# A change to a kernel

A Trainium2 kernel in raw Bass. Each change is traced through the code before it is run; then its result is given, and at the end why.

## The inputs

From the reference program:

~~~python
D_MODEL = 1024
BATCH = 1
SEQ = 512
DEPTH = 1
CHUNK = 64
N_HEADS_A = 4
HEAD_DIM_A = 64
WIDTH_A = N_HEADS_A * 2 * HEAD_DIM_A
Q_BLOCK = 128
N_HEADS_B = 8
HEAD_DIM_B = 64
WIDTH_B = N_HEADS_B * HEAD_DIM_B
N_PREV_CHUNKS = 8
REL_CLIP = 128
IN_COLS = 3 * WIDTH_A + 3 * WIDTH_B + 2 * D_MODEL
N_EXPERTS = 32
TOP_K = 4
D_FF = 1024
SWIGLU_ALPHA = 1.702
SWIGLU_LIMIT = 7.0
EXPERT_BLOCK = 128
DEEPNORM_ALPHA = (2 * DEPTH) ** 0.25
DEEPNORM_BETA = (8 * DEPTH) ** -0.25
LN_EPS = 1e-5
HEAD_DIM = D_MODEL // 16
NSA_HEADS = 6
NSA_KV_GROUPS = 2
NSA_HPG = NSA_HEADS // NSA_KV_GROUPS
CMP_BLOCK = 32
CMP_STRIDE = 16
CMP_HIDDEN = 2 * HEAD_DIM
SLC_BLOCK = 64
SLC_TOPN = 16
WINDOW = 512
NSA_QBLOCK = 64
FORCE_BONUS = 1000.0
NEG_BIG = -1e30
LB_FLOOR = 1e-30
SB_HEADS = 4
SB_QBLOCK = 128
HG_HEADS = 6
HG_KDIM = HEAD_DIM
HG_VDIM = HEAD_DIM
HG_CHUNK = 64
NUM_BUCKETS = 32
MAX_DISTANCE = 128
D_NSA = NSA_HEADS * HEAD_DIM
D_KV = NSA_KV_GROUPS * HEAD_DIM
D_SB = SB_HEADS * HEAD_DIM
def setup_inputs(seed=0):
    out = dict(first_inputs(seed))
    for name, value in second_inputs(seed + 1).items():
        if name != "x":
            out[name + "_2"] = value
    return out
def setup_inputs(seed=0):
    import zlib
    import numpy as np
    out = dict(_drawn_inputs(seed))
    spreads = {}
    factors = {'b_gate': 8.0,
     'lambda_q1': 24.477,
     'lambda_k1': 3.869,
     'lambda_q2': 4.906,
     'lambda_k2': 6.718,
     'subln_w': 5.452,
     'rel_bias': 8.0,
     'w_branch_b': 3.459,
     'b_router': 8.0,
     'b_exp_in': 8.0,
     'b_exp_out': 8.0,
     'cmp_pos_2': 8.0,
     'w_ck1_2': 5.547,
     'w_ck2_2': 5.529,
     'hg_norm_w_2': 5.943,
     'rel_bias_2': 5.089,
     'ln_b_2': 2.667}
    for name, (base, spread) in spreads.items():
        noise = np.random.default_rng([zlib.crc32(name.encode()), seed]).standard_normal(out[name].shape)
        drawn = base * np.exp(spread * noise) if base else spread * noise
        out[name] = jnp.asarray(drawn.astype(out[name].dtype))
    for name, factor in factors.items():
        out[name] = (out[name] * factor).astype(out[name].dtype)
    return out
~~~

## The kernel

This version passes the check below. Parts that the changes do not touch are left out, as marked.

~~~python
import concourse.bass as bass
from concourse import mybir
from contextlib import ExitStack
F32 = mybir.dt.float32
BF16 = mybir.dt.bfloat16
F32R = mybir.dt.float32r
I32 = mybir.dt.int32
U32 = mybir.dt.uint32
ALU = mybir.AluOpType
ACT = mybir.ActivationFunctionType
AX = mybir.AxisListType
ds = bass.ds
P = 128
D = 1024
S = 512
NT = S // P
NK = D // P
# ... lines 18 to 24 left out
NE, TOPK, FF = 32, 4, 1024
BLOCK = 128
MAX_BLOCKS = 48
SLOTS = S * TOPK
LIMIT, SWI = 7.0, 1.702
LOG_FLOOR = -69.07755278982137
C_ID, C_GT, C_LT, C_ONE, C_IOTA, C_DIST, C_P, C_END = 0, 128, 256, 384, 512, 640, 1152, 1160
# ... lines 32 to 37 left out
def column_tiles(w, first, width=P):
# ... lines 39 to 42 left out
def overlaid(nc, stack, name, shape):
    whole = stack.enter_context(nc.sbuf_tensor(name, shape, F32))
    size = 4
    for n in shape[1:]:
        size *= n
    return whole, nc.alloc_sbuf_tensor_at(name + "_lower", shape, F32R, offset=nc.sbuf_base - size)
# ... lines 49 to 56 left out
    def sb(self, name, shape, dt=F32):
        return self.stack.enter_context(self.nc.sbuf_tensor(f"{self.name}_{name}", shape, dt))
    def overlaid(self, name, shape):
        return overlaid(self.nc, self.stack, f"{self.name}_{name}", shape)
    def sem(self, name):
        if self.spent is None:
            return self.stack.enter_context(self.nc.semaphore(f"{self.name}_{name}"))
        self.spent.append(self.nc.alloc_semaphore(f"{self.name}_{name}"))
        return self.spent[-1]
# ... lines 66 to 70 left out
        self.done = {n: 0 for n in names}
# ... lines 72 to 74 left out
        for name, count in counts.items():
# ... lines 76 to 80 left out
    def __init__(self, hi, lo, whole=None):
        self.hi, self.lo, self.whole = hi, lo, whole
# ... lines 83 to 85 left out
    nc.tensor.matmul(out, lhs.hi, rhs.hi, start=start, stop=False)
    nc.tensor.matmul(out, lhs.hi, rhs.lo, start=False, stop=False)
    return nc.tensor.matmul(out, lhs.lo, rhs.hi, start=False, stop=stop)
# ... lines 89 to 98 left out
        self.nc, self.k, self.A, self.alibi = nc, k, A, alibi
# ... lines 100 to 264 left out
    b.update((name, k.attention[name]) for name in ATTENTION_SEMS)
# ... lines 266 to 269 left out
    at = b["tiles_done"] + u * N
# ... lines 271 to 277 left out
        for piece in between[max(0, t - BETWEEN_LAG) * per_step:max(0, t + 1 - BETWEEN_LAG) * per_step]:
# ... lines 279 to 292 left out
            if it["first"] and (n == 0 or items.tiles[n - 1]["i"] != it["i"]):
# ... lines 294 to 303 left out
    at = b["tiles_done"] + u * N
# ... lines 305 to 322 left out
                nc.vector.scalar_tensor_tensor(out=e, in0=it["bias"](u), scalar=0.1 * NEG, in1=e,
                                               op0=ALU.is_gt, op1=ALU.mult)
# ... lines 325 to 336 left out
    at = b["tiles_done"] + u * N
# ... lines 338 to 366 left out
def heads_stage(nc, name, k, units, load, projections, items, values, place, copy_out, keys=None):
    with Stage(nc, name) as st:
        raw, upper = st.sb("raw", [P, projections, NK, P]), st.sb("upper", [P, projections, NK, P], F32R)
        lower = st.sb("lower", [P, projections, NK, P], F32R)
        w = Split(upper, lower)
        b = attention_buffers(k, st)
        w_in, w_hi, w_split, projected, evacuated, v_hi, v_lo, v_ps, v_sb, zeroed = (k.units[x] for x in UNIT_SEMS)
        w_hi0 = k.units.done["w_split"]
        loads = 16 * k.loads_per_unit
# ... lines 376 to 378 left out
        PIECES = [(n, c) for n in range(projections) for c in range(NK)]
# ... lines 380 to 489 left out
        def load(sp, u, raw):
            return [sp.dma_start(raw[:, n, :, :], column_tiles(w, first + u * P))
                    for n, first in enumerate((first_q, first_k))]
# ... lines 493 to 495 left out
        heads_stage(nc, name, k, 4, load, 2, Items(tiles), v, dict(q=q), copy_out, keys=kt[:, :])
HEADS_SEMS = ("ready", "transposed", "sum_ready", "std_ready", "weight_in", "weight_ready", "tile_out")
# ... lines 498 to 502 left out
        ready, transposed, sum_ready, std_ready, weight_in, weight_ready, tile_out = (
            k.heads[x] for x in HEADS_SEMS)
# ... lines 505 to 569 left out
def merge_stage(nc, k, A, oa_t, ob_t, m_t):
# ... lines 571 to 573 left out
    with Stage(nc, "merge") as st:
        raw1, lower1 = st.overlaid("raw", [P, 24, P])
        raw, lower = [k.ahead_tiles[:, 0:24, :], raw1[:, :, :]], [k.ahead_lower_tiles[:, 0:24, :], lower1[:, :, :]]
        upper = [st.sb(f"upper{p}", [P, 24, P], F32R)[:, :, :] for p in range(2)]
# ... lines 578 to 581 left out
        gates, merged, tmp = st.sem("gates"), st.sem("merged"), st.sb("tmp", [P, S])
        w_hi, w_lo = st.sem("w_hi"), st.sem("w_lo")
# ... lines 584 to 628 left out
        def _(act):
# ... lines 630 to 636 left out
            with act.Fori(0, NK // 2) as q:
                for p in range(2):
                    f = q * 2 + p
                    act.wait_ge(merged, f + 1)
                    for g in range(2):
                        act.wait_ge(gates_ps, f * 2 + g + 1)
                        nc.scalar.activation(sig[:, g, :], k.bank[g][:, :], ACT.Sigmoid, bias=bcol[:, g:g + 1])\
                            .then_inc(gates, 1)
# ... lines 645 to 648 left out
        def _(dve):
# ... lines 650 to 653 left out
            with dve.Fori(0, NK) as f:
                dve.wait_ge(branches_ps, f + 1)
                dve.wait_ge(gates, f * 2 + 3)
# ... lines 657 to 663 left out
OUTPUT_SEMS = ("w0_in", "w1_in", "m_hi", "m_lo", "w_hi", "w_lo", "product", "added")
def output_stage(nc, name, k, w_dram, m_t, m_lower, x):
    o = k.output.done["w0_in"]
    with Stage(nc, name) as st:
        raw1, lower1 = st.overlaid("w", [P, NK, 512])
        raws = [k.ahead[:, :, :], raw1[:, :, :]]
        w = [Split(k.x_parts.lo, k.ahead_lower[:, :, :]), Split(st.sb("upper", [P, NK, 512], F32R)[:, :, :],
                                                                lower1[:, :, :])]
        m = Split(k.x_parts.hi, m_lower)
        w0_in, w1_in, m_hi, m_lo, w_hi, w_lo, product, added = (k.output[n] for n in OUTPUT_SEMS)
# ... lines 674 to 679 left out
        def _(act):
            for c in range(2):
                act.wait_ge(*loaded[c])
                for t in range(NK):
                    if c == 0:
                        nc.scalar.copy(m.hi[:, t, :], m_t[:, t, :]).then_inc(m_hi, 1)
                    nc.scalar.copy(w[c].hi[:, t, :], raws[c][:, t, :]).then_inc(w_hi, 1)
        @block.gpsimd
        def _(pool):
            for c in range(2):
                for t in range(NK):
                    pool.wait_ge(w_hi, 2 * NK * o + NK * c + t + 1)
                    split_lower(nc.gpsimd, raws[c][:, t, :], w[c].hi[:, t, :], w[c].lo[:, t, :]).then_inc(w_lo, 1)
        @block.tensor
        def _(pe):
            for c in range(2):
                for i in range(NT):
# ... lines 697 to 699 left out
                    for t in range(NK):
                        if n == 0:
                            pe.wait_ge(m_lo, NK * o + t + 1)
                        if i == 0:
                            pe.wait_ge(w_lo, 2 * NK * o + NK * c + t + 1)
# ... lines 705 to 708 left out
        def _(dve):
            for t in range(NK):
                dve.wait_ge(m_hi, NK * o + t + 1)
                split_lower(nc.vector, m_t[:, t, :], m.hi[:, t, :], m.lo[:, t, :]).then_inc(m_lo, 1)
            for c in range(2):
                for i in range(NT):
                    n = c * NT + i
                    xs = x[:, i, 512 * c:512 * c + 512]
                    dve.wait_ge(product, 2 * NT * o + n + 1)
                    nc.vector.scalar_tensor_tensor(out=xs, in0=xs, scalar=ALPHA, in1=k.bank[n % 4][:, :],
                                                   op0=ALU.mult, op1=ALU.add).then_inc(added, 1)
# ... lines 720 to 732 stand in the diff
        logits, top, idx = st.sb("logits", [P, NT, NE]), st.sb("top", [P, NT, 8]), st.sb("idx", [P, NT, 8], U32)
        idxf, nmax, wsum = st.sb("idxf", [P, NT, 8]), st.sb("nmax", [P, NT]), st.sb("wsum", [P, NT])
        pick = st.sb("pick", [P, NT, TOPK, NE])
        chosen = st.sb("chosen", [P, NT, NE])
        counts, nb, ends = st.sb("counts", [P, NE]), st.sb("nb", [P, NE]), st.sb("ends", [P, NE])
# ... lines 738 to 744 left out
        before = st.sb("before", [P, MAX_BLOCKS, NE])
        slots, token, row, isnone = (st.sb(n, [P, MAX_BLOCKS]) for n in ("slots", "token", "row", "isnone"))
        token_i = st.sb("token_i", [P, MAX_BLOCKS], I32)
        w_in, logits_ps = st.sem("w_in"), st.sem("logits_ps")
        exped, chosen_ready, counted = (st.sem(n) for n in ("exped", "chosen_ready", "counted"))
        slot_ready, hot, listed = st.sem("slot_ready"), st.sem("hot"), st.sem("listed")
        top_ready, wr_split, s0 = st.sem("top_ready"), k.split["lo_ready"], k.split.done["lo_ready"]
        wr_hi = st.sb("wr_hi", [P, NK, NE], F32R)
# ... lines 753 to 759 stand in the diff
            sp.dma_start(wr[:, :, :], A["w_router"][0].rearrange("(k p) n -> p k n", p=P)).then_inc(w_in, 16)
            sp.dma_start(br[:, :], row_broadcast(A["b_router"][0])).then_inc(w_in, 16)
            for g in range(3):
# ... lines 763 to 772 stand in the diff
                           allow_small_or_imprecise_dtypes=True).then_inc(slot_ready, 1)
            for g in range(2):
                pool.wait_ge(bias_hi, g + 1)
                nc.gpsimd.tensor_tensor(full[:, :], full[:, :], hi[:, :], ALU.subtract)
# ... lines 777 to 816 left out
        def _(dve):
# ... lines 818 to 820 left out
            split_lower(nc.vector, wr[:, :, :], wr_hi[:, :, :], wr_parts.lo).then_inc(wr_split, 1)
# ... lines 822 to 843 left out
            nc.vector.reciprocal(wsum[:, :], wsum[:, :])
            dve.drain()
            nc.vector.tensor_tensor(r.weight[:, :, :], r.weight[:, :, :],
                                    wsum[:, :].unsqueeze(2).to_broadcast([P, NT, TOPK]), ALU.mult)
# ... lines 848 to 854 stand in the diff
                                               op0=ALU.is_gt, op1=ALU.add)
                dve.drain()
            nc.vector.tensor_tensor_scan(ends[:, :], nb[:, :], zero[:, :], 0.0, ALU.add, ALU.add)
            dve.drain()
            nc.vector.tensor_tensor(starts[:, :], ends[:, :], nb[:, :], ALU.subtract)
            nc.vector.tensor_tensor(before[:, :, :],
                                    k.const[:, C_IOTA:C_IOTA + MAX_BLOCKS].unsqueeze(2).to_broadcast([P, MAX_BLOCKS, NE]),
                                    ends[:, :].unsqueeze(1).to_broadcast([P, MAX_BLOCKS, NE]), ALU.is_ge)
            dve.drain()
# ... lines 864 to 872 stand in the diff
            nc.vector.tensor_tensor(picked[:, :, :, :], pick[:, :, :, :],
                                    dest[:, :, :].unsqueeze(2).to_broadcast([P, NT, TOPK, NE]), ALU.mult)
            dve.drain()
            nc.vector.tensor_reduce(destk[:, :], picked[:, :, :, :].rearrange("p i c e -> p (i c) e"), AX.X, ALU.add)
# ... lines 877 to 902 left out
            nc.vector.tensor_scalar(r.token[:, 0:MAX_BLOCKS].bitcast(I32), token_i[:, :], 2, None, ALU.arith_shift_right)
            nc.vector.memset(r.token[:, MAX_BLOCKS:MAX_BLOCKS + 2], 0)
    k.split.counted(lo_ready=1)
# ... lines 906 to 912 stand in the diff
                                  for n in range(4))
        sel = [st.sb(f"sel{p}", [96, P], BF16) for p in range(2)]
        g2, u2, sg2, a2 = ([st.sb(f"{n}{half}", [P, 512]) for half in range(2)] for n in ("g", "u", "sg", "a"))
        y = st.sb("y", [P, D])
# ... lines 917 to 952 stand in the diff
                nc.gpsimd.tensor_copy(tok[:, p:p + 1], r.token[:, ds(j, 1)])
                pool.drain()
# ... lines 955 to 1116 stand in the diff
        first_added = st.sem("first_added")
        y_in = [st.sem(f"y{i}_in") for i in range(NT)]
        rows = k.y_slots[0:SLOTS, :].rearrange("(i p c) n -> i p c n", p=P, c=TOPK)
        block = st.block()
# ... lines 1121 to 1142 left out
def nsa_keys_stage(nc, k, A, n, scratch):
# ... lines 1144 to 1146 left out
    with Stage(nc, "nsakv") as st:
# ... lines 1148 to 1161 left out
        w_in, pos_in, table_in = k.split["w_in"], st.sem("pos_in"), st.sem("table_in")
        c1_in = [st.sem("ck1_in"), st.sem("cv1_in")]
        hi_ready, lo_ready = k.split["hi_ready"], k.split["lo_ready"]
        projected, evacuated, blocks = k.split["projected"], k.split["copied"], st.sem("blocks")
        hid_ps, arg_ready, tanh_ready, hid_ready = (st.sem(x) for x in ("hid_ps", "arg_ready", "tanh_ready", "hid_ready"))
        cmp_ps, nat_ps = st.sem("cmp_ps"), st.sem("nat_ps")
# ... lines 1168 to 1210 left out
        def _(pe):
# ... lines 1212 to 1223 left out
            for c in range(2):
                pe.wait_ge(c1_in[c], (64, 32)[c])
                pe.wait_ge(blocks, c + 1)
                for g, bank in enumerate((2, 3)):
                    rows, cols = slice(HD * g, HD * g + HD), slice(c * N_CMP, (c + 1) * N_CMP)
# ... lines 1229 to 1273 left out
    k.split.counted(hi_ready=5, lo_ready=5, projected=4, w_in=48, copied=4)
def nsa_attention_stage(nc, k, A, n, out):
    w2 = A["w_in_2"][0]
    with Stage(nc, "nsa_heads") as st:
        q = [st.sb(f"q{g}", [P, S]) for g in range(2)]
        tiles = []
        for i in range(NT):
            for g in range(2):
                for br in range(3):
                    keys = N_CMP if br == 0 else (i + 1) * P
                    kt = (n.kc_t, n.ks_t, n.kw_t)[br]
                    if br == 0:
                        first = BW - 481 - P * i
                        cols = slice(first, first + 16 * (N_CMP - 1) + 1, 16)
                    else:
                        cols = slice((NT - 1 - i) * P, S)
# ... lines 1290 to 1295 left out
                    tiles.append(dict(
                        i=i, keys=keys, q=q[g][:, i * P:(i + 1) * P], kt=kt[:, 0:keys],
                        bias=lambda u, g=g, cols=cols: n.table[:, ds(u + 3 * g, 1), cols]
                            .rearrange("p o n -> p (o n)"),
                        v=value, out=(HD * g, HD), first=br == 0, last=br == 2, masked=br == 0 and i == 0,
                        scale=lambda u, i=i, c=9 * g + br: n.gates[:, i, ds(u * 3 + c, 1)]))
        out4 = out.rearrange("p i (g d) -> p i g d", g=2)
        def load(sp, u, raw):
            return [sp.dma_start(raw[:, 0, :, HD * g:HD * g + HD], column_tiles(w2, Q2 + 192 * g + u * HD, HD))
                    for g in range(2)]
# ... lines 1306 to 1312 left out
def stick_breaking_stage(nc, k, A, out_t):
# ... lines 1314 to 1318 left out
    with Stage(nc, "sb") as st:
# ... lines 1320 to 1324 left out
        ex, ls, rest = ([st.sb(f"{x}{p}", [P, W]) for p in range(2)] for x in ("ex", "ls", "rest"))
        w_in, hi_ready, lo_ready = k.split["w_in"], k.split["hi_ready"], k.split["lo_ready"]
        projected, q_sb, v_sb = k.split["projected"], k.split["copied"], st.sem("v_sb")
        z_ps, z_read, log_ready, rest_ready = (st.sem(x) for x in ("z_ps", "z_read", "log_ready", "rest_ready"))
        between, sum_ready, a_exp, a_ready, o_ps, o_sb = (st.sem(x) for x in (
# ... lines 1330 to 1466 left out
    k.split.counted(hi_ready=3, lo_ready=3, projected=5, w_in=16, copied=4)
# ... lines 1468 to 1479 left out
        q_in, v_in, hi_ready, lo_ready = k.split["w_in"], k.split["late_in"], k.split["hi_ready"], k.split["lo_ready"]
# ... lines 1481 to 1581 left out
    k.split.counted(hi_ready=3, lo_ready=3, projected=2 * HG_UNITS + NT, w_in=16, copied=HG_UNITS)
# ... lines 1583 to 1722 left out
def silu_stage(nc, k, A, m_t):
# ... lines 1724 to 1726 left out
    with Stage(nc, "silu") as st:
# ... lines 1728 to 1734 left out
        hi_ready, lo_ready = k.split["hi_ready"], k.split["lo_ready"]
        z_ps, sg_ready, gated = k.split["projected"], st.sem("sg_ready"), st.sem("gated")
# ... lines 1737 to 1784 left out
    k.split.counted(hi_ready=NK, lo_ready=NK, projected=NK, w_in=32, copied=0)
def store_stage(nc, k, out):
    with Stage(nc, "store") as st:
        stored = st.sem("stored")
# ... lines 1789 to 1799 left out
def program(nc, A, out):
    k = Kernel()
    k.spent = []
    with ExitStack() as stack:
        def sb(name, shape, dt=F32):
            return stack.enter_context(nc.sbuf_tensor(name, shape, dt))
        k.bank = [stack.enter_context(nc.psum_tensor(f"bank{n}", [P, 512], F32)) for n in range(8)]
        k.const = sb("const", [P, C_END])
# ... lines 1808 to 1812 left out
        k.x_parts = Split(sb("x_hi", [P, NK, S], F32R)[:, :, :], sb("x_lo", [P, NK, S], F32R)[:, :, :])
# ... lines 1814 to 1822 left out
        k.row_stored, k.band_stored, k.t5_stored, k.mask_in, k.lam_ready = (
            stack.enter_context(nc.semaphore(n)) for n in ("row_stored", "band_stored", "t5_stored", "mask_in", "lam_ready"))
# ... lines 1825 to 1832 left out
        k.output = SharedSemaphores(nc, stack, "output", OUTPUT_SEMS)
# ... lines 1834 to 1836 left out
        with ExitStack() as mixer:
            def msb(name, shape, dt=F32):
                return mixer.enter_context(nc.sbuf_tensor(name, shape, dt))
# ... lines 1840 to 1846 left out
            with ExitStack() as s2:
                table = s2.enter_context(nc.sbuf_tensor("alibi_table", [P, 4, S], F32))
                oa = s2.enter_context(nc.sbuf_tensor("oa", [P, NT, WA], F32))
                setup_stage(nc, k, A, table)
                layer_norm_stage(nc, "ln0", k, k.x, x_t=k.x_parts, following=(A["ln1_g"][0], A["ln1_b"][0]),
                                 first=FirstNorm(nc, k, A, table))
# ... lines 1853 to 1872 left out
        with ExitStack() as moe:
            def rsb(name, shape, dt=F32):
                return moe.enter_context(nc.sbuf_tensor(name, shape, dt))
            r = Kernel()
            r.weight, r.expert = rsb("weight", [P, NT, TOPK]), rsb("expert", [P, MAX_BLOCKS])
# ... lines 1878 to 1884 stand in the diff
            combine_stage(nc, k, r, k.x)
        free_semaphores(nc, k.spent)
        w2 = A["w_in_2"][0]
        layer_norm_stage(nc, "ln2", k, k.x, x_t=k.x_parts,
                         ahead=column_tiles(w2, KC2, 3 * P), following=(A["ln_g_2"][0], A["ln_b_2"][0]))
        with ExitStack() as mixer:
            def msb(name, shape, dt=F32):
                return mixer.enter_context(nc.sbuf_tensor(name, shape, dt))
            m_t, m_lower = overlaid(nc, mixer, "mixed_t", [P, NK, S])
            with ExitStack() as s2:
                def nsb(name, shape, dt=F32):
                    return s2.enter_context(nc.sbuf_tensor(name, shape, dt))
# ... lines 1897 to 1900 left out
                n.gates = nsb("gates", [P, NT, 18])
# ... lines 1902 to 1907 left out
            with ExitStack() as s2:
                def hsb(name, shape):
                    return s2.enter_context(nc.sbuf_tensor(name, shape, F32))
# ... lines 1911 to 1953 left out
    arrays, A = {}, {}
# ... lines 1955 to 1957 left out
        A[name] = nc.dram_tensor(f"in_{name}_dram", a.shape, mybir.dt.from_np(a.dtype), kind="ExternalInput").ap()
# ... lines 1959 to 1962 left out
~~~

## The check

Each version is built for the chip and then run in the instruction-level simulator with its race detector on. The run must end, and the outputs must be finite and agree with the reference within bounds. A version can fail by a data race, a semaphore race, a deadlock, NaN or inf, wrong values, a read of memory that it has not written, or a refusal by the build. The simulator fills memory that was never written with NaN and refuses most reads of bytes that still belong to an earlier tile.

## Change 1, to the kernel above

~~~diff
--- before.py
+++ after.py
@@ -720,13 +720,12 @@
                     dve.drain()
                     statistics(nc, k, i, (c,))
     k.output.counted(w0_in=1)
-HALVES = 12
+PIECES, INNER = 12, 8
 LOADED, SPLIT = 8, 4
-PIECES = [(c, kh) for c in (0, FF, 512, FF + 512) for kh in range(2)] + [(c, kh) for kh in range(2) for c in (0, 512)]
 def weight_piece(A, e, h):
-    col, kh = PIECES[h]
-    w = A["w_exp_in" if h < 8 else "w_exp_out"][0].rearrange("e (k p) n -> e p k n", p=P)
-    return w[ds(e, 1), :, 4 * kh:4 * kh + 4, col:col + 512].rearrange("o p k n -> (o p) k n")
+    col, pair = ((h // 4) * FF, h % 4) if h < INNER else (0, h - INNER)
+    w = A["w_exp_in" if h < INNER else "w_exp_out"][0].rearrange("e (k p) n -> e p k n", p=P)
+    return w[ds(e, 1), :, 2 * pair:2 * pair + 2, col:col + FF].rearrange("o p k n -> (o p) k n")
 def route_stage(nc, k, A, r):
     with Stage(nc, "route", k.spent) as st:
         (wr, wr_lower), br = st.overlaid("wr", [P, NK, NE]), st.sb("br", [P, NE])
@@ -753,7 +752,7 @@
         wr_parts = Split(wr_hi[:, :, :], wr_lower[:, :, :])
         full, hi = st.sb("full", [96, 3 * FF]), st.sb("hi", [96, 3 * FF], BF16)
         bias_in, bias_hi, bias_rest = st.sem("bias_in"), st.sem("bias_hi"), st.sem("bias_rest")
-        expert_ready = st.sem("expert_ready")
+        total = st.sb("total", [P, 2], I32)
         block = st.block()
         @block.sync
         def _(sp):
@@ -763,10 +762,8 @@
                 rows = full[32 * g:32 * g + 32, :]
                 sp.dma_start(rows[:, 0:2 * FF], A["b_exp_in"][0]).then_inc(bias_in, 16)
                 sp.dma_start(rows[:, 2 * FF:3 * FF], A["b_exp_out"][0]).then_inc(bias_in, 16)
-            sp.wait_ge(expert_ready, 1)
-            e = sp.value_load(r.expert_i[0:1, 0:1], min_val=0, max_val=NE - 1)
-            for h in range(LOADED):
-                sp.dma_start(r.ring[h][:, :, :], weight_piece(A, e, h)).then_inc(r.piece_in[h], 16)
+            for h in range(INNER):
+                sp.dma_start(r.ring[h][:, :, :], weight_piece(A, 0, h)).then_inc(r.piece_in[h], 16)
         @block.gpsimd
         def _(pool):
             nc.gpsimd.iota(slot_no[:, :], pattern=[[P * TOPK, NT], [1, TOPK]], base=1, channel_multiplier=TOPK,
@@ -848,7 +845,7 @@
             dve.wait_ge(counted, 1)
             nc.vector.tensor_copy(counts[:, :], k.bank[4][:, 0:NE])
             dve.drain()
-            nc.vector.tensor_scalar(nb[:, :], counts[:, :], 0.0, None, ALU.is_gt)
+            nc.vector.tensor_scalar(nb[:, :], counts[:, :], 0.0, None, ALU.is_ge)
             dve.drain()
             for n in range(1, S // BLOCK):
                 nc.vector.scalar_tensor_tensor(out=nb[:, :], in0=counts[:, :], scalar=float(n * BLOCK), in1=nb[:, :],
@@ -864,9 +861,15 @@
             nc.vector.tensor_reduce(r.expert[:, :], before[:, :, :], AX.X, ALU.add)
             nc.vector.tensor_scalar(starts[:, :], starts[:, :], float(BLOCK), None, ALU.mult)
             dve.drain()
+            nc.vector.tensor_scalar(r.expert[:, :], r.expert[:, :], float(NE - 1), None, ALU.min)
+            nc.vector.tensor_copy(total[:, 0:1], ends[:, NE - 1:NE])
+            dve.drain()
             nc.vector.tensor_copy(r.expert_i[:, 0:MAX_BLOCKS], r.expert[:, :])
-            nc.vector.tensor_copy(r.expert_i[:, MAX_BLOCKS:MAX_BLOCKS + 1], ends[:, NE - 1:NE])
-            dve.drain().then_inc(expert_ready, 1)
+            nc.vector.tensor_scalar(total[:, 1:2], total[:, 0:1], 1, None, ALU.bitwise_and)
+            dve.drain()
+            nc.vector.tensor_tensor(total[:, 0:1], total[:, 0:1], total[:, 1:2], ALU.add)
+            dve.drain()
+            nc.vector.tensor_scalar(r.expert_i[:, MAX_BLOCKS:MAX_BLOCKS + 1], total[:, 0:1], 2, None, ALU.subtract)
             for i in range(NT):
                 nc.vector.tensor_tensor(dest[:, i, :], k.bank[i][:, 0:NE], starts[:, :], ALU.add)
             dve.drain()
@@ -906,7 +909,7 @@
 def experts_stage(nc, k, A, r):
     with Stage(nc, "moe", k.spent) as st:
         ring, lower, piece_in = r.ring, r.lower, r.piece_in
-        upper = [st.sb(f"upper{s}", [P, 4, 512], F32R) for s in range(SPLIT)]
+        upper = [st.sb(f"upper{s}", [P, 2, FF], F32R) for s in range(SPLIT)]
         rows_in = [k.ahead[:, 2 * p:2 * p + 2, :].rearrange("p a b -> p (a b)") for p in range(2)]
         tok, dst = st.sb("tok", [P, 2], U32), st.sb("dst", [P, 1], U32)
         x_hi, x_lo, a_hi, a_lo = (k.x_parts.hi[:, 2 * n:2 * n + 2, :].rearrange("p a (b t) -> p (a b) t", t=P)
@@ -917,36 +920,57 @@
         rows_sem = [st.sem(f"rows{p}_in") for p in range(2)]
         used, hi_ready, lo_ready = st.sem("used"), st.sem("hi_ready"), st.sem("lo_ready")
         x_ps, x_hi_ready, x_lo_ready, sel_ready = (st.sem(n) for n in ("x_ps", "x_hi_ready", "x_lo_ready", "sel_ready"))
-        g_ready, sg_ready, a_ready = (st.sem(n) for n in ("g_ready", "sg_ready", "a_ready"))
+        g_ready, u_ready, sg_ready, a_ready = (st.sem(n) for n in ("g_ready", "u_ready", "sg_ready", "a_ready"))
         a_ps, a_hi_ready, a_lo_ready = (st.sem(n) for n in ("a_ps", "a_hi_ready", "a_lo_ready"))
         y_sb, y_free, stored = st.sem("y_sb"), st.sem("y_free"), st.sem("stored")
         block = st.block()
-        def use(j, h):
-            return LOADED + HALVES * j + h + 1
-        def each_block(eng, body, before=None):
-            count = eng.value_load(r.expert_i[0:1, MAX_BLOCKS:MAX_BLOCKS + 1], min_val=0, max_val=MAX_BLOCKS)
+        def at(q, p, scale, offset=0):
+            return scale * p + offset if q is None else q * (2 * scale) + (scale * (2 + p) + offset)
+        def piece(q, p, h):
+            return (INNER * p if q is None else q * (2 * PIECES) + (INNER + PIECES + PIECES * p)) + h
+        def slot(q, p, h):
+            return (0 if q is None else 4 - 4 * p) % LOADED + h & LOADED - 1
+        def landed(q, p, h):
+            if q is None:
+                return 16 * (p + h // LOADED) + 16
+            return q * 48 + 16 * (4 + h // LOADED if p else 3 + (h - 4) // LOADED) + 16
+        def each_pair(eng, iteration, last, before=None):
+            rest = eng.value_load(r.expert_i[0:1, MAX_BLOCKS:MAX_BLOCKS + 1], min_val=NE - 2, max_val=MAX_BLOCKS - 2)
             if before:
                 before()
-            with eng.Fori(0, MAX_BLOCKS // 2) as q:
-                for p in range(2):
-                    with eng.If(q * 2 + p < count):
-                        body(q, p, q * 2 + p)
+            iteration(None, 0)
+            iteration(None, 1)
+            with eng.Fori(0, MAX_BLOCKS // 2 - 1) as q:
+                with eng.If(q * 2 < rest):
+                    iteration(q, 0)
+                    iteration(q, 1)
+            last(rest)
+        def is_first(q, p):
+            return q is None and p == 0
+        def is_second(q, p):
+            return q is None and p == 1
+        LAST = INNER + PIECES
         @block.sync
         def _(sp):
-            def body(q, p, j):
-                e = sp.value_load(r.expert_i[0:1, ds(j, 1)], min_val=0, max_val=NE - 1)
-                def load(pieces):
-                    for h in pieces:
-                        s = (HALVES * p + h) % LOADED
-                        sp.wait_ge(used, use(j, h - LOADED))
-                        sp.dma_start(ring[s][:, :, :], weight_piece(A, e, h)).then_inc(piece_in[s], 16)
-                if p == 0:
-                    with sp.If(q > 0):
-                        load(range(LOADED))
-                    load(range(LOADED, HALVES))
-                else:
-                    load(range(HALVES))
-            each_block(sp, body)
+            def expert(j):
+                return sp.value_load(r.expert_i[0:1, ds(j, 1)], min_val=0, max_val=NE - 1)
+            def load(e, s, n, h):
+                sp.wait_ge(used, n + 1)
+                sp.dma_start(ring[s][:, :, :], weight_piece(A, e, h)).then_inc(piece_in[s], 16)
+            def iteration(q, p):
+                if is_first(q, p):
+                    return
+                e = expert(at(q, p, 1))
+                for h in range(INNER):
+                    load(e, slot(q, p, h), piece(q, p, h - LOADED), h)
+                e = expert(at(q, p, 1, -1))
+                for h in range(INNER, PIECES):
+                    load(e, slot(q, p, h), piece(q, p, h - LOADED), h)
+            def last(rest):
+                e = expert(rest + 1)
+                for n in range(4):
+                    load(e, slot(0, 0, n), rest * PIECES + (LAST + n - LOADED), INNER + n)
+            each_pair(sp, iteration, last)
         @block.gpsimd
         def _(pool):
             def gather(p, j):
@@ -955,162 +979,203 @@
                 nc.gpsimd.indirect_dma_start(
                     out=rows_in[p][:, :], out_offset=None, in_=k.h1[:, :],
                     in_offset=bass.IndirectOffsetOnAxis(ap=tok[:, p:p + 1], axis=0)).then_inc(rows_sem[p], 16)
-            def body(q, p, j):
-                pool.wait_ge(x_ps, j * 2 + 2)
-                gather(p, j + 2)
-                pool.wait_ge(y_sb, j * 2 + 4)
+            def scatter(j, evacuated, done):
+                pool.wait_ge(y_sb, evacuated)
                 nc.gpsimd.tensor_copy(dst[:, :], r.row[:, ds(j, 1)])
                 pool.drain()
                 nc.gpsimd.indirect_dma_start(
                     out=k.y_slots[:, :], out_offset=bass.IndirectOffsetOnAxis(ap=dst[:, 0:1], axis=0),
                     in_=y[:, :], in_offset=None).then_inc(stored, 16)
-                pool.wait_ge(stored, j * 16 + 16)
+                pool.wait_ge(stored, done)
                 pool.sem_inc(y_free, 1)
-            def start():
+            def iteration(q, p):
+                pool.wait_ge(x_ps, at(q, p, 2, 2))
+                gather(p, at(q, p, 1, 2))
+                if not is_first(q, p):
+                    scatter(at(q, p, 1, -1), at(q, p, 2), at(q, p, 16))
+            def before():
                 gather(0, 0)
                 gather(1, 1)
-            each_block(pool, body, start)
+            each_pair(pool, iteration, lambda rest: scatter(rest + 1, rest * 2 + 4, rest * 16 + 32), before)
             pool.drain()
         @block.tensor
         def _(pe):
-            def transpose_rows(q, p, j):
-                pe.wait_ge(rows_sem[p], q * 16 + 16)
+            def transpose_rows(p, loads):
+                pe.wait_ge(rows_sem[p], loads)
                 for half in range(2):
                     for c in range(4):
                         t = half * 4 + c
                         last = nc.tensor.transpose(k.bank[6 + half][:, c * P:(c + 1) * P],
                                                    rows_in[p][:, t * P:(t + 1) * P], k.ident)
                     last.then_inc(x_ps, 1)
-            def start():
-                pe.drain().then_inc(used, LOADED)
-                transpose_rows(0, 0, 0)
-            def products(j, h, bank, first, last, hi, lo, bias_cols, p):
-                s, u = (HALVES * p + h) % LOADED, h % SPLIT
-                if first:
-                    nc.tensor.matmul(bank, sel[p][:, :], r.bias[:, bias_cols:bias_cols + 512], start=True, stop=False)
-                pe.wait_ge(lo_ready, HALVES * j + h + 1)
-                for t in range(4):
-                    w_lo = lower[s][:, t, :]
-                    nc.tensor.matmul(bank, hi[:, t, :], upper[u][:, t, :], start=False, stop=False)
-                    nc.tensor.matmul(bank, hi[:, t, :], w_lo, start=False, stop=False)
-                    done = nc.tensor.matmul(bank, lo[:, t, :], upper[u][:, t, :], start=False, stop=last and t == 3)
+            def add_bias(p, bank, cols):
+                nc.tensor.matmul(k.bank[bank][:, :], sel[p][:, :], r.bias[:, cols:cols + 512], start=True, stop=False)
+            def products(n, s, h, bank, hi, lo):
+                u, pair = h % SPLIT, h % 4
+                pe.wait_ge(lo_ready, n + 1)
+                for t in range(2):
+                    f = 2 * pair + t
+                    for c in range(2):
+                        to, cols = k.bank[bank + c][:, :], slice(512 * c, 512 * c + 512)
+                        nc.tensor.matmul(to, hi[:, f, :], upper[u][:, t, cols], start=False, stop=False)
+                        nc.tensor.matmul(to, hi[:, f, :], lower[s][:, t, cols], start=False, stop=False)
+                        done = nc.tensor.matmul(to, lo[:, f, :], upper[u][:, t, cols], start=False, stop=f == NK - 1)
                 done.then_inc(used, 1)
-            def transpose_half(j, half):
-                pe.wait_ge(a_ready, j * 2 + half + 1)
+            def transpose_half(half, ready):
+                pe.wait_ge(a_ready, ready)
                 for c in range(4):
                     last = nc.tensor.transpose(k.bank[6 + half][:, c * P:(c + 1) * P],
                                                a2[half][:, c * P:(c + 1) * P], k.ident)
                 last.then_inc(a_ps, 1)
-            def body(q, p, j):
-                pe.wait_ge(sel_ready, j + 1)
-                for h in range(8):
-                    col, kh = PIECES[h]
-                    if h < 2:
-                        pe.wait_ge(x_lo_ready, j * 2 + kh + 1)
-                    products(j, h, k.bank[h // 2][:, :], kh == 0, kh == 1, x_hi[:, 4 * kh:4 * kh + 4, :],
-                             x_lo[:, 4 * kh:4 * kh + 4, :], col, p)
-                    if h == 5:
-                        transpose_half(j, 0)
-                pe.wait_ge(y_sb, j * 2 + 2)
-                for h in range(8, HALVES):
-                    col, kh = PIECES[h]
-                    if h % 2 == 0:
-                        pe.wait_ge(a_lo_ready, j * 2 + kh + 1)
-                    products(j, h, k.bank[4 + h % 2][:, :], kh == 0, kh == 1, a_hi[:, 4 * kh:4 * kh + 4, :],
-                             a_lo[:, 4 * kh:4 * kh + 4, :], 2 * FF + col, p)
-                    if h == 8:
-                        transpose_half(j, 1)
-                    if h == 10:
-                        transpose_rows(q + p, 1 - p, j + 1)
-            each_block(pe, body, start)
+            def outputs(p, first_number, slots):
+                for c in range(2):
+                    add_bias(p, 4 + c, 2 * FF + 512 * c)
+                for n in range(4):
+                    products(first_number + n, slots[n], INNER + n, 4, a_hi, a_lo)
+            def iteration(q, p):
+                first = is_first(q, p)
+                pe.wait_ge(sel_ready, at(q, p, 1, 1))
+                pe.wait_ge(x_lo_ready, at(q, p, 2, 2))
+                for h in range(INNER):
+                    if h % 4 == 0:
+                        if not first:
+                            pe.wait_ge((g_ready, u_ready)[h // 4], at(q, p, 2))
+                        for c in range(2):
+                            add_bias(p, h // 2 + c, FF * (h // 4) + 512 * c)
+                    products(piece(q, p, h), slot(q, p, h), h, 2 * (h // 4), x_hi, x_lo)
+                    if not first and h in (3, 4):
+                        transpose_half(h - 3, at(q, p, 2, h - 4))
+                if not first:
+                    pe.wait_ge(a_lo_ready, at(q, p, 2))
+                transpose_rows(1 - p, 16 * (p + 1) if q is None else q * 16 + 16 * (p + 2))
+                if not first:
+                    if not is_second(q, p):
+                        pe.wait_ge(y_sb, at(q, p, 2, -2))
+                    outputs(1 - p, piece(q, p, INNER), [slot(q, p, h) for h in range(INNER, PIECES)])
+            def last(rest):
+                pe.wait_ge(x_lo_ready, rest * 2 + 6)
+                for half in range(2):
+                    transpose_half(half, rest * 2 + 3 + half)
+                pe.wait_ge(y_sb, rest * 2 + 2)
+                pe.wait_ge(a_lo_ready, rest * 2 + 4)
+                outputs(1, rest * PIECES + LAST, [slot(0, 0, n) for n in range(4)])
+            each_pair(pe, iteration, last, lambda: transpose_rows(0, 16))
         @block.scalar
         def _(act):
-            def tokens_hi(j):
+            def tokens_hi(ready):
                 for half in range(2):
-                    act.wait_ge(x_ps, j * 2 + half + 1)
+                    act.wait_ge(x_ps, ready + half)
                     nc.scalar.copy(x_hi[:, 4 * half:4 * half + 4, :], k.bank[6 + half][:, :]).then_inc(x_hi_ready, 1)
-            def output(j):
-                act.wait_ge(used, use(j, HALVES - 1))
-                act.wait_ge(y_free, j + 1)
+            def output(done, free):
+                act.wait_ge(used, done)
+                act.wait_ge(y_free, free)
                 for c in range(2):
                     nc.scalar.copy(y[:, 512 * c:512 * c + 512], k.bank[4 + c][:, :]).then_inc(y_sb, 1)
-            def activations_hi(j, half):
-                act.wait_ge(a_ps, j * 2 + half + 1)
+            def activations_hi(half, ready):
+                act.wait_ge(a_ps, ready)
                 nc.scalar.copy(a_hi[:, 4 * half:4 * half + 4, :], k.bank[6 + half][:, :]).then_inc(a_hi_ready, 1)
-            def body(q, p, j):
-                for h in range(HALVES):
-                    if h == 10:
-                        activations_hi(j, 0)
-                    s, round_ = (HALVES * p + h) % LOADED, (HALVES * p + h) // LOADED
-                    act.wait_ge(piece_in[s], 16 * (2 * HALVES // LOADED * q + round_ + 1))
-                    act.wait_ge(used, use(j, h - SPLIT))
-                    nc.scalar.copy(upper[h % SPLIT][:, :, :], ring[s][:, :, :]).then_inc(hi_ready, 1)
-                    if h == 1:
-                        tokens_hi(j)
-                    if h == 3 and p == 0:
-                        with act.If(q > 0):
-                            output(j - 1)
-                    elif h == 3:
-                        output(j - 1)
-                    if h in (5, 9):
-                        half = (5, 9).index(h)
-                        act.wait_ge(g_ready, j * 2 + half + 1)
-                        nc.scalar.activation(sg2[half][:, :], g2[half][:, :], ACT.Sigmoid, scale=SWI)\
-                            .then_inc(sg_ready, 1)
-                activations_hi(j, 1)
-            each_block(act, body)
-            count = act.value_load(r.expert_i[0:1, MAX_BLOCKS:MAX_BLOCKS + 1], min_val=1, max_val=MAX_BLOCKS)
-            output(count - 1)
+            def upper_part(s, h, loads, free):
+                act.wait_ge(piece_in[s], loads)
+                if not isinstance(free, int) or free > 0:
+                    act.wait_ge(used, free)
+                nc.scalar.copy(upper[h % SPLIT][:, :, :], ring[s][:, :, :]).then_inc(hi_ready, 1)
+            def gate_sigmoid(half, ready):
+                act.wait_ge(g_ready, ready)
+                nc.scalar.activation(sg2[half][:, :], g2[half][:, :], ACT.Sigmoid, scale=SWI).then_inc(sg_ready, 1)
+            def iteration(q, p):
+                first = is_first(q, p)
+                for h in range(INNER if first else PIECES):
+                    upper_part(slot(q, p, h), h, landed(q, p, h), piece(q, p, h - SPLIT + 1))
+                    if h == 3 and not first and not is_second(q, p):
+                        output(piece(q, p, 0), at(q, p, 1, -1))
+                    if not first and h in (7, 8):
+                        activations_hi(h - 7, at(q, p, 2, h - 8))
+                    if not first and h in (9, 10):
+                        gate_sigmoid(h - 9, at(q, p, 2, h - 8))
+                if first:
+                    for half in range(2):
+                        gate_sigmoid(half, half + 1)
+                tokens_hi(at(q, p, 2, 3))
+            def last(rest):
+                for n in range(4):
+                    upper_part(slot(0, 0, n), n, rest * 24 + 48, rest * PIECES + (LAST + n - SPLIT + 1))
+                    if n == 3:
+                        output(rest * PIECES + LAST, rest + 1)
+                for half in range(2):
+                    activations_hi(half, rest * 2 + 3 + half)
+                output(rest * PIECES + LAST + 4, rest + 2)
+            each_pair(act, iteration, last, lambda: tokens_hi(1))
         @block.vector
         def _(dve):
-            def tokens_lo(j):
+            def tokens_lo(ready):
                 for half in range(2):
                     part = slice(4 * half, 4 * half + 4)
-                    dve.wait_ge(x_hi_ready, j * 2 + half + 1)
+                    dve.wait_ge(x_hi_ready, ready + half)
                     nc.vector.tensor_tensor(x_lo[:, part, :].rearrange("p t n -> p (t n)"), k.bank[6 + half][:, :],
                                             x_hi[:, part, :].bitcast(F32).rearrange("p t n -> p (t n)"),
                                             ALU.subtract).then_inc(x_lo_ready, 1)
-            def start():
-                dve.drain().then_inc(y_sb, 2)
+            def before():
                 dve.drain().then_inc(y_free, 1)
-            def gates(j, half):
-                dve.wait_ge(used, use(j, 4 * half + 1))
-                nc.vector.tensor_scalar(g2[half][:, :], k.bank[2 * half][:, :], LIMIT, None, ALU.min)\
-                    .then_inc(g_ready, 1)
-            def activations(j, half):
-                dve.wait_ge(used, use(j, 4 * half + 3))
-                nc.vector.tensor_scalar(u2[half][:, :], k.bank[2 * half + 1][:, :], LIMIT, -LIMIT, ALU.min, ALU.max)
+                tokens_lo(1)
+            def select(j, p):
+                nc.vector.tensor_scalar(sel[p][:, :], k.const[0:96, C_P + 1:C_P + 2].to_broadcast([96, P]),
+                                        r.expert[0:96, ds(j, 1)], None, ALU.is_equal).then_inc(sel_ready, 1)
+            def gates(done):
+                dve.wait_ge(used, done)
+                for half in range(2):
+                    nc.vector.tensor_scalar(g2[half][:, :], k.bank[half][:, :], LIMIT, None, ALU.min)                        .then_inc(g_ready, 1)
+            def inputs(done):
+                dve.wait_ge(used, done)
+                for half in range(2):
+                    nc.vector.tensor_scalar(u2[half][:, :], k.bank[2 + half][:, :], LIMIT, -LIMIT, ALU.min, ALU.max)                        .then_inc(u_ready, 1)
+            def gated_input(half):
                 dve.drain()
                 nc.vector.scalar_tensor_tensor(out=u2[half][:, :], in0=u2[half][:, :], scalar=1.0,
                                                in1=g2[half][:, :], op0=ALU.add, op1=ALU.mult)
+            def activations(half, ready):
                 dve.drain()
-                dve.wait_ge(sg_ready, j * 2 + half + 1)
-                nc.vector.tensor_tensor(a2[half][:, :], u2[half][:, :], sg2[half][:, :], ALU.mult)\
-                    .then_inc(a_ready, 1)
-            def activations_lo(j, half):
+                dve.wait_ge(sg_ready, ready)
+                nc.vector.tensor_tensor(a2[half][:, :], u2[half][:, :], sg2[half][:, :], ALU.mult)                    .then_inc(a_ready, 1)
+            def activations_lo(half, ready):
                 part = slice(4 * half, 4 * half + 4)
-                dve.wait_ge(a_hi_ready, j * 2 + half + 1)
+                dve.wait_ge(a_hi_ready, ready)
                 nc.vector.tensor_tensor(a_lo[:, part, :].rearrange("p t n -> p (t n)"), k.bank[6 + half][:, :],
                                         a_hi[:, part, :].bitcast(F32).rearrange("p t n -> p (t n)"),
                                         ALU.subtract).then_inc(a_lo_ready, 1)
-            def body(q, p, j):
-                nc.vector.tensor_scalar(sel[p][:, :], k.const[0:96, C_P + 1:C_P + 2].to_broadcast([96, P]),
-                                        r.expert[0:96, ds(j, 1)], None, ALU.is_equal).then_inc(sel_ready, 1)
-                for h in range(HALVES):
-                    if h in (5, 9):
-                        gates(j, (5, 9).index(h))
-                    if h in (7, 11):
-                        activations(j, (7, 11).index(h))
-                    if h == 10:
-                        activations_lo(j, 0)
-                    s = (HALVES * p + h) % LOADED
-                    dve.wait_ge(hi_ready, HALVES * j + h + 1)
-                    nc.vector.tensor_tensor(lower[s][:, :, :], ring[s][:, :, :],
-                                            upper[h % SPLIT][:, :, :].bitcast(F32), ALU.subtract).then_inc(lo_ready, 1)
-                    if h == 1:
-                        tokens_lo(j)
-                activations_lo(j, 1)
-            each_block(dve, body, start)
+            def lower_part(n, s, h):
+                dve.wait_ge(hi_ready, n + 1)
+                nc.vector.tensor_tensor(lower[s][:, :, :], ring[s][:, :, :],
+                                        upper[h % SPLIT][:, :, :].bitcast(F32), ALU.subtract).then_inc(lo_ready, 1)
+            def iteration(q, p):
+                first = is_first(q, p)
+                if not first:
+                    inputs(INNER if is_second(q, p) else piece(q, p, -4))
+                for h in range(INNER if first else PIECES):
+                    if h == INNER:
+                        gates(piece(q, p, 4))
+                    lower_part(piece(q, p, h), slot(q, p, h), h)
+                    if h == 0:
+                        select(at(q, p, 1), p)
+                    if not first:
+                        if h in (0, 2):
+                            gated_input(h // 2)
+                        if h in (1, 3):
+                            activations(h // 2, at(q, p, 2, h // 2 - 1))
+                        if h in (8, 9):
+                            activations_lo(h - 8, at(q, p, 2, h - 9))
+                if first:
+                    gates(4)
+                tokens_lo(at(q, p, 2, 3))
+            def last(rest):
+                inputs(rest * PIECES + LAST - 4)
+                for half in range(2):
+                    lower_part(rest * PIECES + LAST + half, slot(0, 0, half), half)
+                    gated_input(half)
+                    activations(half, rest * 2 + 3 + half)
+                for half in range(2):
+                    activations_lo(half, rest * 2 + 3 + half)
+                    lower_part(rest * PIECES + LAST + 2 + half, slot(0, 0, 2 + half), 2 + half)
+            each_pair(dve, iteration, last, before)
 def combine_stage(nc, k, r, x):
     with Stage(nc, "combine") as st:
         ys = [st.sb(f"ys{i}", [P, TOPK, D]) for i in range(NT - 1)]
@@ -1878,7 +1943,7 @@
             r.expert_i = rsb("expert_i", [P, MAX_BLOCKS + 1], I32)
             r.row, r.token = rsb("row", [P, MAX_BLOCKS], U32), rsb("token", [P, MAX_BLOCKS + 2], U32)
             r.bias = rsb("bias", [96, 3 * FF], BF16)
-            r.ring, r.lower = zip(*(overlaid(nc, moe, f"piece{s}", [P, 4, 512]) for s in range(LOADED)))
+            r.ring, r.lower = zip(*(overlaid(nc, moe, f"piece{s}", [P, 2, FF]) for s in range(LOADED)))
             r.piece_in = [moe.enter_context(nc.semaphore(f"piece{s}_in")) for s in range(LOADED)]
             route_stage(nc, k, A, r)
             experts_stage(nc, k, A, r)
~~~

### Trace

1. The hunks in order.
 - `weight_piece` now cuts [2 k-tiles × 1024 columns], with 8 inner and 4 outer pieces.
 - Route adds `total` [P,2] I32 and drops `expert_ready`. SP loads expert 0 into `ring[0..7]` with no wait.
 - `nb` uses `is_ge`. `r.expert` is clipped to 31, and column 48 of `expert_i` becomes the even-rounded total minus 2.
 - `upper` and `ring` change shape. `each_block` becomes `each_pair` with `at`, `piece`, `slot` and `landed`.
 - All five engine programs of the expert stage are rewritten, with banks 0-7, `u_ready` added, and `used` and `y_sb` no longer seeded.

2. Shapes. [P,4,512] and [P,2,1024] are both 8192 bytes per partition. Inner h=0..3 gives columns 0:1024, h=4..7 gives 1024:2048, and outer h=8..11 gives pairs 0..3 of `w_exp_out`, columns 0:1024. K-tiles 0..7 are each covered once. `total` adds 8 bytes.

3. Block count. Counts are never negative, so every expert has at least one block and block 0 belongs to expert 0; the constant load `weight_piece(A, 0, h)` is therefore right. The most blocks is 32 + floor((2048−32)/128) = 47, rounded to 48. `rest` lies in 30..46, inside `min_val=NE - 2` and `max_val`. The loop has 23 trips and runs q < rest/2, giving N = rest+2 blocks.

4. Is the integer chain ordered on DVE? `ends` was drained long before. Copy into `total[0]`, drain, and into `total[1]`, drain, add in place, drain, subtract: each read follows a drain. The `min` in place on `r.expert` follows the drain after its reduction, and `expert_i` is copied after another. For total 35: 35&1=1, 36, rest 34. An odd total adds a block with expert 31. The lines making its empty slots are left out; partial blocks already need such slots.

5. Numbering. Iteration j≥1 starts at 8+12(j−1). `piece` gives 8 for (None,1), 20 for j=2, 32 for j=3, and 44 for q=1, p=0. In `slot`, addition binds tighter than `&`, so the starts are 0, 0, 4, 0, 4. For j=2, h=0..3 (numbers 20..23) `landed` gives 48 through (−4)//8=−1, and 64 for h=4..11. For j=3, h=0 is number 32, 80. The last pieces begin at 12·rest+20, slot 4, loads 24·rest+48; with rest=30, number 380, 380//8+1=48 loads, 768 matches.

6. Can SP overwrite a piece in use? Its wait is `used` ≥ (n−8)+1. `used` rises after PE's last matmul of a piece, behind `lo_ready` and `hi_ready`, so ACT and DVE are finished with it too. Each slot has one load in flight and its own semaphore, as the Trainium skill's DMA page wants. The first eight fills carry no wait in route; they touch `ring`, allocated apart from route's own tiles. What ends the previous stage is in left-out lines, though the `wr` load starts there equally early.

7. `upper[h%4]`: ACT waits for `used` ≥ n−3, meaning piece n−4 is used. Every start is a multiple of 4, so indices agree, in `last` too. For n≤3 the wait is skipped and nothing has used the tile.

8. Banks 0-3. PE in iteration j writes 0,1 after `g_ready` ≥ 2j and 2,3 after `u_ready` ≥ 2j, two increments per block. DVE `gates` reads 0,1 at `used` ≥ start+4 while PE is in 2,3. `inputs` reads 2,3 at `used` ≥ start−4, which is all eight inner pieces of j−1; for j=1 it is 8. Each bank begins with a bias matmul, `start=True`, and ends at f=7.

9. Banks 6,7 alternate between rows and activations. PE enters iteration j after `x_lo_ready` ≥ 2j+2, so both ACT and DVE have read the rows. Activation transposes wait for `a_ready` 2j−1 and 2j. The next rows transpose waits for `a_lo_ready` ≥ 2j. In `last`, x_lo_ready ≥ 2·rest+6 equals 2(N+1), made by iteration N−1. `rows_sem` waits run 16, 16, 32, 32, 48 for the rows of blocks 0..4, matching alternate gathers.

10. Banks 4,5 and `y`. PE waits for `y_sb` ≥ 2j−2 before outputs of j−1; ACT evacuates j−2 at h=3 of iteration j. That output needs `y_free` ≥ j−1: one from DVE plus j−2 scatters, blocks 0..j−3. Pool scatters j−1 at `y_sb` ≥ 2j, waits for `stored` ≥ 16j, and only then raises `y_free`. The end has 2·rest+4=2N and 16·rest+32=16N. The first Pool increment needs an output that already waited for DVE's, so the two sources cannot be confused.

11. Is `sel[p]` overwritten early? Outputs of j−2 read it in iteration j−1, before piece start−4. `select` comes after `hi_ready` ≥ start+1, and ACT had waited for `used` ≥ start−3. Closed.

12. `g2` and `sg2`. Gates of block j come after DVE waited for `sg_ready` ≥ 2j, so ACT's reads are over. ACT rewrites `sg2` after passing `a_ps` ≥ 2j, which implies the DVE products finished. `a2` is rewritten after DVE saw `a_hi_ready` of the previous block. `u2` has drains before each dependent read. `x_hi` and `a_hi` are rewritten after transposes that follow their matmuls on PE, where the skill's TensorE page gives program-order completion.

13. Deadlock, middle trip. DVE makes `a_ready` at h=1 and 3 using `sg_ready` from the previous iteration. PE transposes after h=3 and 4, ACT copies at h=7 and 8 needing `used` of h=3 and 4, and DVE subtracts at h=8 and 9. `gates` at h=8 needs only pieces 0..3; the sigmoids follow at h=9,10. PE then has `a_lo_ready`. In `last`, ACT copies all four uppers, evacuates N−2, then copies activations; DVE lowers 2 and 3 after those. Nothing waits on its own successor.

14. Indices: `expert_i` 47 and 48 of 49, `token` 49 of 50, `row` 47 of 48. The gather for N+1 has no `rows_sem` wait on either side of the diff, though a closing `pool.drain()` follows it; it writes `rows_in[1]`, whose last reader PE already passed by `x_ps`, and what later uses `k.ahead` is left out.

15. Weighing: the riskiest new access is route's early fill of `ring`, whose first reader is held by `act.wait_ge(piece_in[s], loads)`; within the pipeline it is the reload closed by `sp.wait_ge(used, n + 1)`. All counts agree at first, middle and last trips. The forecast is a pass, with residual risk in unseen stage boundaries.

Verdict before the run: it passes the check (chance of passing: 83 in 100).

### Result

The version passed the check. It also gave the right result on a Trainium2 chip.

## Why change 1 passed

A near version failed with a data race:

~~~text
RaceCondition: Single-core race (core 0)
READ(moe_u0) without proper synchronization with prior op WRITE(moe_u0) which is DVE instruction #582, but this READ is only synchronized with DVE instructions through #579.
Prior Instruction I-5070 : DVE TensorScalarPtr wait:S[moe_used]>=8 out=[dt.float32@moe_u0_set:[[512, 128], [1, 512]]] in=[dt.float32@bank2_set:[[512, 128], [1, 512]], 7, -7] op0=AluOpType.min reverse0=False op1=AluOpType.max reverse1=False apply_transpose=False is_tensor_scalar_addr=False is_scalar_tensor_tensor=False is_tensor_tensor_scan=False negate_second_output=False  update:S[moe_u_ready]++1
[cut]
~~~

From that version to this one:

~~~diff
--- before.py
+++ after.py
@@ -1130,7 +1130,9 @@
                     nc.vector.tensor_scalar(u2[half][:, :], k.bank[2 + half][:, :], LIMIT, -LIMIT, ALU.min, ALU.max)                        .then_inc(u_ready, 1)
             def gated_input(half):
+                dve.drain()
                 nc.vector.scalar_tensor_tensor(out=u2[half][:, :], in0=u2[half][:, :], scalar=1.0,
                                                in1=g2[half][:, :], op0=ALU.add, op1=ALU.mult)
             def activations(half, ready):
+                dve.drain()
                 dve.wait_ge(sg_ready, ready)
                 nc.vector.tensor_tensor(a2[half][:, :], u2[half][:, :], sg2[half][:, :], ALU.mult)                    .then_inc(a_ready, 1)
@@ -1170,5 +1172,4 @@
                     lower_part(rest * PIECES + LAST + half, slot(0, 0, half), half)
                     gated_input(half)
-                    dve.drain()
                     activations(half, rest * 2 + 3 + half)
                 for half in range(2):
~~~

The easiest place to break is `u2`, which DVE writes and reads back. In iteration (None, 1), `inputs(8)` writes `u2[0]` and `u2[1]`. Then come `lower_part`, `select` and `gated_input(0)`, whose `scalar_tensor_tensor` reads `u2[0]`. The `dve.drain()` at the head of `gated_input` orders that read, and the one at the head of `activations` orders the in-place result before the multiply into `a2`.

The near version lacked both. Its message names I-5070, DVE #582, the clamp of `bank2` by 7 and -7 into `moe_u0` after `used` >= 8, and a DVE read synchronized only through #579. The reader is not printed; it is likely the `scalar_tensor_tensor` of `gated_input(0)`. The `hi_ready` wait between them counts ACT's copies and says nothing of #582.

The deciding rule is in the message and in the Trainium skill's VectorE page: queue order and the automatic flush do not make a same-engine read-after-write safe. Its PSUM page says an explicit drain waits until the engine is idle. The code before the change also had a drain between the clamp and the read. Whether the near version reads stale data on a chip is not run; other DVE instructions stand between, and the VectorE page measured one intervening op as enough.

The trace in hindsight. The forecast was right. Step 12 decided it: "`u2` has drains before each dependent read" is the very point the near version lacked, though it gave it one sentence and named neither drain.

Step 13 is false in "DVE lowers 2 and 3 after those": in `last`, DVE runs `activations_lo` 0, piece 2, `activations_lo` 1, piece 3, so piece 2 needs only the first activation copy. The no-deadlock finding stands.

Recounts agree elsewhere: at most 47 blocks, `rest` 30 to 46, piece 380 with 768.

Steps 4, 6 and 14 rested on left-out lines (empty slots, stage boundaries, later use of `k.ahead`). The passes in the simulator and on the chip settle these for the inputs run only.

To carry over. When a change splits a DVE chain into helpers with other DVE work between them, check that a drain, or a wait that shows the write complete, stands between each DVE write and the DVE read of the same bytes; a wait on another engine's unrelated count does not serve.
